# A change to a kernel

A Trainium2 kernel in Tile for eight cores. Each change is traced through the code before it is run; then its result is given, and at the end why.

## The inputs

From the reference program:

~~~python
D_MODEL = 1024
BATCH = 1
SEQ = 1024
DEPTH = 2
N_META = 16
D_CONV = 512
CONV_A_WIDTH = 3
DN_HEADS = 4
DN_HEAD_DIM = 128
DN_DIM = DN_HEADS * DN_HEAD_DIM
DN_CONV_WIDTH = 4
DN_CHUNK = 64
D_MIX = D_CONV + DN_DIM
IN_DIM = 3 * D_CONV + 4 * DN_DIM + 2 * DN_HEADS
SWA_HEADS = 16
SWA_KV_HEADS = 4
SWA_HEAD_DIM = 64
SWA_WINDOW = 128
SWA_BLOCK = 128
D_FF = 2816
FFN_CONV_WIDTH = 3
EPS = 1e-6
N_EVEN = (DEPTH + 1) // 2
N_ODD = DEPTH // 2
kernel_name = "hybrid_shortconv_gdn_swa_convffn_meta"
_drawn_inputs = setup_float32
def setup_float32(seed: int = 0) -> dict:
    key = jax.random.key(0)
    ks = jax.random.split(key, 24)
    nrm = lambda k, s, scale: jax.random.normal(k, s, jnp.float32) * scale
    gain = lambda k, s: 1.0 + 0.05 * jax.random.normal(k, s, jnp.float32)
    dt = jnp.exp(jax.random.uniform(ks[7], (N_EVEN, DN_HEADS), jnp.float32, np.log(1e-3), np.log(1e-1)))
    return {
        "x": nrm(ks[0], (BATCH, SEQ, D_MODEL), 1.0),
        "meta_tokens": nrm(ks[1], (N_META, D_MODEL), 1.0),
        "attn_norm_w": gain(ks[2], (DEPTH, D_MODEL)),
        "ffn_norm_w": gain(ks[3], (DEPTH, D_MODEL)),
        "mix_w_in": nrm(ks[4], (N_EVEN, D_MODEL, IN_DIM), D_MODEL ** -0.5),
        "conv_a_w": nrm(ks[5], (N_EVEN, CONV_A_WIDTH, D_CONV), CONV_A_WIDTH ** -0.5),
        "dn_conv_w": nrm(ks[6], (N_EVEN, DN_CONV_WIDTH, 3 * DN_DIM), DN_CONV_WIDTH ** -0.5),
        "dn_a_log": jnp.log(jax.random.uniform(ks[8], (N_EVEN, DN_HEADS), jnp.float32, 1.0, 16.0)),
        "dn_dt_bias": dt + jnp.log(-jnp.expm1(-dt)),
        "dn_norm_w": gain(ks[9], (N_EVEN, DN_HEAD_DIM)),
        "mix_w_out": nrm(ks[10], (N_EVEN, D_MIX, D_MODEL), D_MIX ** -0.5),
        "swa_wq": nrm(ks[11], (N_ODD, D_MODEL, SWA_HEADS * SWA_HEAD_DIM), D_MODEL ** -0.5),
        "swa_wk": nrm(ks[12], (N_ODD, D_MODEL, SWA_KV_HEADS * SWA_HEAD_DIM), D_MODEL ** -0.5),
        "swa_wv": nrm(ks[13], (N_ODD, D_MODEL, SWA_KV_HEADS * SWA_HEAD_DIM), D_MODEL ** -0.5),
        "swa_q_norm_w": gain(ks[14], (N_ODD, SWA_HEAD_DIM)),
        "swa_k_norm_w": gain(ks[15], (N_ODD, SWA_HEAD_DIM)),
        "swa_sinks": nrm(ks[16], (N_ODD, SWA_HEADS), 0.5),
        "swa_wo": nrm(ks[17], (N_ODD, SWA_HEADS * SWA_HEAD_DIM, D_MODEL), (SWA_HEADS * SWA_HEAD_DIM) ** -0.5),
        "ffn_w_up": nrm(ks[18], (DEPTH, D_MODEL, 2 * D_FF), D_MODEL ** -0.5),
        "ffn_conv_w": nrm(ks[19], (DEPTH, FFN_CONV_WIDTH, D_FF), FFN_CONV_WIDTH ** -0.5),
        "ffn_w_down": nrm(ks[20], (DEPTH, D_FF, D_MODEL), D_FF ** -0.5),
    }
def setup_float32(seed=0):
    import zlib
    import numpy as np
    out = dict(_drawn_inputs(seed))
    spreads = {}
    factors = {'swa_q_norm_w': 8.0, 'swa_k_norm_w': 8.0, 'swa_sinks': 8.0}
    for name, (base, spread) in spreads.items():
        noise = np.random.default_rng([zlib.crc32(name.encode()), seed]).standard_normal(out[name].shape)
        drawn = base * np.exp(spread * noise) if base else spread * noise
        out[name] = __import__('jax').numpy.asarray(drawn.astype(out[name].dtype))
    for name, factor in factors.items():
        out[name] = (out[name] * factor).astype(out[name].dtype)
    return out
def setup_inputs():
    return {k: jnp.asarray(v).astype(jnp.bfloat16) for k, v in setup_float32(0).items()}
~~~

## The kernel

This version passes the check below. Parts that the changes do not touch are left out, as marked.

~~~python
import numpy as np
import ml_dtypes
from concourse import mybir, bass
from concourse.libnrt import PhysicalAddress, get_dma_mask_from_physical, logical_to_physical_core_id
from concourse.kernels.custom_comms.operand import DstId, remote_transfer
BF = mybir.dt.bfloat16
F16 = mybir.dt.float16
F32 = mybir.dt.float32
AF = mybir.ActivationFunctionType
OP = mybir.AluOpType
GROUPS = [list(range(8))]
EPS = 1e-6
T = 520
C = 104
NCH = 5
HALO0 = 10
W0 = T + HALO0
HF = 8
EXT = 144
KW = 247
CAXES = ("core_b", "hbm")
NEG = -1e30
NSEM = 32
TW = (312, 208)
TO = (0, 312)
# ... lines 26 to 75 left out
def _flush(cc, locals_, keep):
    for n, e in enumerate(locals_):
        if e[1] and n < len(locals_) - keep:
            cc.wait_inc(e[0], e[1], block_collective=True, acquire_for_writing=e[2])
            e[1] = 0
# ... lines 81 to 94 left out
        order = sorted(range(len(todo)), key=lambda q: (todo[q][0] // 4 == me // 4))
# ... lines 96 to 110 left out
def kernel(tc, ins, outs):
# ... lines 112 to 114 left out
    d_triu = nc.inline_tensor(triu_np.reshape(128, -1), name="k_triu")
# ... lines 116 to 118 left out
    cc_ = pid % 4
    ss_ = pid // 4
    with tc.sbuf_pool(name="sb", bufs=1) as sb, tc.psum_pool(name="pp", bufs=1) as pp:
        stack = [sb]
        opened = {}
        def push(name):
            cm_ = tc.sbuf_pool(name=name, bufs=1, reuse_waits="tile")
            opened[name] = cm_
            stack.append(cm_.__enter__())
        def pop(name):
            stack.pop()
            opened[name].__exit__(None, None, None)
        def st(name, shape, dt=F16, **kw):
            return stack[-1].tile(shape, dt, name=name, **kw)
        def P2(name="p2"):
            return pp.tile([128, 2, 512], F32, name=name, tag="p2", bufs=3)
        def P1(name="p1", dt=F32):
            return pp.tile([128, 512 if dt == F32 else 1024], dt, name=name, tag="p1", bufs=2)
# ... lines 137 to 142 left out
        rR0 = [rBig[:, 8 * T:r1].rearrange("p (j m t) -> p j m t", j=3, m=2),
               rBig[:, r1:14 * T].rearrange("p (j m t) -> p j m t", j=3, m=2)]
        o1 = 14 * T + 8 * TW[0]
        rOp = [rBig[:, 14 * T:o1].bitcast(F16).rearrange("p (c i t) -> p c i t", c=4, i=2),
               rBig[:, o1:22 * T].bitcast(F16).rearrange("p (c i t) -> p c i t", c=4, i=2)]
        f1 = 8 * 3 * 256
        rF = [rBig[0:C, 0:f1].rearrange("p (r n f) -> p r n f", r=8, n=3),
              rBig[0:C, f1:f1 + 8 * 2 * 256].rearrange("p (r n f) -> p r n f", r=8, n=2)]
        hxp = [[st(f"hx{n}{b}", [128, 4, 2, TW[b]]) for b in range(2)] for n in range(2)]
        hxp.append(hxp[0])
        hq = [[st(f"hq{n}{b}", [4, TW[b]], F32) for b in range(2)] for n in range(3)]
        hext_n = [HF, EXT, HF]
        he = [st(f"he{n}", [128, 4, 2, hext_n[n]]) for n in range(3)]
        heq = [st(f"heq{n}", [4, hext_n[n]], F32) for n in range(3)]
        rR1 = [st(f"rR1{b}", [128, 3, 2, TW[b]], BF) for b in range(2)]
        rR = [rR0, [t[:] for t in rR1]]
        res = st("res", [128, 2, T], F32)
        id16 = st("id16", [128, 128])
        con = st("con", [128, 3 * 128 + 9 * C], BF)
        tri = st("tri", [128, 2, C], F32)
        sm = st("sm", [128, 2], F32)
        NR = 70
        pr = st("pr", [NR, 128], BF)
        pr2 = st("pr2", [NR, 128], BF)
        nc.gpsimd.memset(pr2[:], 0.0)
        prm = st("prm", [128, NR], F32)
        gsc = st("gsc", [C, 2], BF)
        snk = st("snk", [C, 4], BF)
        wout = st("wout", [128, 4, 2, 256], BF)
        wup = [st("wup0", [128, 8, 2, 704], BF), None]
        wdn = [st("wdn0", [128, 6, 4, 256], BF), None]
        onesF = st("onesF", [128, 128], F32)
        nc.gpsimd.memset(onesF[:], 1.0)
        mhalf = st("mhalf", [128, 1], F32)
        nc.gpsimd.memset(mhalf[:], -0.5)
        epc = st("epc", [128, 2], F32)
        nc.gpsimd.memset(epc[:, 0:1], EPS)
        nc.gpsimd.memset(epc[:, 1:2], 4 * EPS)
        ya = st("ya", [128, T], BF)
        ybp = [st(f"yb{b}", [128, 3 - b, C]) for b in range(2)]
# ... lines 183 to 185 left out
        win = st("win", [128, 8, 7, 128], BF)
        wba = st("wba", [128, 8, 2], BF)
        dgc = st("dgc", [128, 15, 128], BF)
        xr = st("xr", [106, 5, 256], BF)
# ... lines 190 to 192 left out
        push("pA1")
        x = ins["x"][0]
        meta = ins["meta_tokens"]
        dma = nc.sync.dma_start
        xt = st("xt", [106, 5, 1024], BF)
        fA = st("fA", [26, 1024], BF)
        fB = st("fB", [26, 1024], BF)
        nc.vector.memset(fA[:], 0.0)
        xc = bass.ds(cc_ * 256, 256)
        dma(out=xt[:, 1, :], in_=x[bass.ds(ss_ * 520 + 80, 106), :])
        dma(out=xt[:, 2, :], in_=x[bass.ds(ss_ * 520 + 186, 106), :])
        nc.scalar.dma_start(out=con[:], in_=d_const[:, :])
        dma(out=xt[:, 3, :], in_=x[bass.ds(ss_ * 520 + 292, 106), :])
        nc.gpsimd.memset(pr[:], 0.0)
        nc.scalar.dma_start(out=pr[0:8, :], in_=ins["attn_norm_w"][0].rearrange("(k p) -> k p", p=128))
        dma(out=xt[:, 4, :], in_=x[bass.ds(ss_ * 520 + 398, 106), :])
        dma(out=fB[:], in_=x[494:520, :])
        dma(out=fA[10:26, :], in_=meta[:, :])
        dma(out=xt[26:106, 0, :], in_=x[bass.ds(ss_ * 520, 80), :])
        dma(out=sm[:], in_=d_sm[bass.ds(pid * 128, 128), :])
        wi = ins["mix_w_in"][0]
        wiv = wi[:, 0:3584].rearrange("(k p) (g f) -> p k g f", p=128, g=7)
        def load_win(g):
            dma(out=win[:, :, g, :], in_=wiv[:, :, g, bass.ds(cc_ * 128, 128)])
        load_win(4)
        dma(out=pr[17:29, :],
            in_=ins["dn_conv_w"][0].rearrange("t (g f) -> g t f", g=3)[:, :, bass.ds(cc_ * 128, 128)])
        load_win(3)
        load_win(5)
        wbv = wi[:, 3584:3592].rearrange("(k p) (g f) -> p k g f", p=128, g=2)
        dma(out=wba[:, :, 0:1], in_=wbv[:, :, 0, bass.ds(cc_, 1)])
        dma(out=wba[:, :, 1:2], in_=wbv[:, :, 1, bass.ds(cc_, 1)])
        dma(out=tri[:].rearrange("p a b -> p (a b)"), in_=d_triu[:, :])
        ident = con[:, 0:128]
        blk = con[:, 128:256]
        ones = con[:, 256:384]
        cm = con[:, 384:].rearrange("p (n c) -> p n c", n=9)
        dma(out=gsc[:, 0:1], in_=ins["dn_a_log"][0:1, :].broadcast_to([C, 1]))
        dma(out=gsc[:, 1:2], in_=ins["dn_dt_bias"][0:1, :].broadcast_to([C, 1]))
        dma(out=pr[14:17, :], in_=ins["conv_a_w"][0])
        dma(out=pr[29:30, :], in_=ins["dn_norm_w"][:, :])
        for g in (0, 2, 1, 6):
            load_win(g)
        dma(out=xr[:, 1:5, :], in_=x[bass.ds(ss_ * 520 + 80, 424), xc].rearrange("(t p) d -> p t d", p=106))
        dma(out=xr[26:106, 0, :], in_=x[bass.ds(ss_ * 520, 80), xc])
        dma(out=fBr[:], in_=x[494:520, xc])
        dma(out=fAr[10:26, :], in_=meta[:, xc])
        wov = ins["mix_w_out"][0].rearrange("(i c p) d -> p c i d", p=128, i=2)
        for i in range(2):
            dma(out=wout[:, :, i, :], in_=wov[:, :, i, :])
        dma(out=pr2[8:10, :], in_=ins["ffn_norm_w"][0, bass.ds(cc_ * 256, 256)].rearrange("(k p) -> k p", p=128))
        dma(out=pr2[10:12, :], in_=ins["attn_norm_w"][1, bass.ds(cc_ * 256, 256)].rearrange("(k p) -> k p", p=128))
        dma(out=pr2[12:14, :], in_=ins["ffn_norm_w"][1, bass.ds(cc_ * 256, 256)].rearrange("(k p) -> k p", p=128))
        sd = dma
        for q in range(2):
            sd(out=pr2[30:31, 64 * q:64 * q + 64], in_=ins["swa_q_norm_w"][:, :])
            sd(out=pr2[31:32, 64 * q:64 * q + 64], in_=ins["swa_k_norm_w"][:, :])
        for l in range(2):
            for tp in range(3):
                r0 = 32 + 18 * l + 6 * tp
                sd(out=pr2[r0:r0 + 5, :], in_=ins["ffn_conv_w"][l, tp, 0:640].rearrange("(k p) -> k p", p=128))
                sd(out=pr2[r0 + 5:r0 + 6, 0:64], in_=ins["ffn_conv_w"][l, tp:tp + 1, 640:704])
        sd(out=snk[:], in_=ins["swa_sinks"][0:1, :].broadcast_to([C, 4]))
        def load_ffn(l):
            v = ins["ffn_w_up"][l].rearrange("(k p) (g f) -> p k g f", p=128, g=2)
            for k in range(8):
                dma(out=wup[l][:, k], in_=v[:, k, :, bass.ds(cc_ * 704, 704)])
            for q in range(4):
                col = ((pid + (1 + q)) % 4) * 256
                dma(out=wdn[l][:, 0:5, q, :],
                    in_=ins["ffn_w_down"][l, 0:640, bass.ds(col, 256)].rearrange("(k p) d -> p k d", p=128))
                dma(out=wdn[l][0:64, 5, q, :], in_=ins["ffn_w_down"][l, 640:704, bass.ds(col, 256)])
        load_ffn(0)
        with tc.collective(
            replica_groups=GROUPS,
            shared_outs=[rS[:], rBig[:]] + [t[:] for t in rR1 + hxp[0] + hxp[1] + hq[0] + hq[1] + hq[2] + he + heq],
            sems=2 * NSEM,
        ) as cc:
            sems = list(cc.sems)
            lsems = []
            def ag(src, dst_of, sem):
                return lambda r: [(4 * (r // 4) + j, 4, src, dst_of(r % 4), sem) for j in range(4)]
            V, A, PE, G = nc.vector, nc.scalar, nc.tensor, nc.gpsimd
            SL = [(n // 3, n % 3) for n in range(NCH)]
            BK = [(0, 0, 3), (1, 3, 2)]
            def v2(ap):
                return ap.rearrange("p (a b) -> p a b", a=2)
            def slot(p, n, w=C, rows=128):
                b, q = SL[n]
                return p[0:rows, b, w * q:w * q + w]
            def bank(p, b, cnt, w=C, rows=128):
                return p[0:rows, b, 0:w * cnt].rearrange("p (n c) -> p n c", n=cnt)
            def col_rsq(name, p, n, scale, eps):
                r = st(name, [C, n], F32)
                V.tensor_scalar(out=r[:], in0=p[0:C, 0:n], scalar1=scale, scalar2=eps, op0=OP.mult, op1=OP.add)
                G.tensor_tensor(out=r[:], in0=r[:], in1=mhalf[0:C, :].broadcast_to([C, n]), op=OP.pow)
                return r
            def diag_bcast(name, r, n):
                d = st(name, [C, n, C], F32, tag="dgb")
                V.tensor_tensor(out=d[:], in0=tri[0:C, 1:2, :].broadcast_to([C, n, C]),
                                in1=r[:, 0:n].unsqueeze(2).broadcast_to([C, n, C]), op=OP.mult)
                p = P2(name + "p")
                for j in range(n):
                    PE.matmul(slot(p, j), lhsT=onesF[0:C, :], rhs=d[:, j, :], start=True, stop=True)
                return p
            def rsq(o, i, scale, eps):
                e = {EPS: 0, 4 * EPS: 1}[eps]
                A.activation(o, i, AF.Sqrt, scale=scale, bias=epc[0:o.shape[0], e:e + 1])
                V.reciprocal(o, o)
# ... lines 302 to 326 left out
            ms.__enter__()
            def proj(g):
                p = P2(f"pj{g}")
                for hf in range(2):
                    for k in range(8):
                        PE.matmul(p[:, hf, 0:265], lhsT=win[:, k, g, :], rhs=hnT[:, k, 265 * hf:265 * hf + 265],
                                  start=(k == 0), stop=(k == 7))
                return p
            def projh(g, o, w):
                p = P1(f"ph{g}")
                for k in range(8):
                    PE.matmul(p[:, 0:w], lhsT=win[:, k, g, :], rhs=hnT[:, k, o:o + w], start=(k == 0), stop=(k == 7))
                return p
            def conv(src, q0, taps):
                p = P2("pcv")
                for hf in range(2):
                    for tp in range(taps):
                        o = HALO0 - (taps - 1) + tp + 260 * hf
                        PE.matmul(p[:, hf, 0:260], lhsT=dgc[:, q0 + tp, :], rhs=src[:, o:o + 260],
                                  start=(tp == 0), stop=(tp == taps - 1))
                return p
            def silu2(p, name):
                th = st(name + "_th", [128, T], F32, tag="th", bufs=2)
                A.activation(v2(th[:]), p[:, :, 0:260], AF.Tanh, scale=0.5)
                y = st(name, [128, T])
                V.scalar_tensor_tensor(out=v2(y[:]), in0=v2(th[:]), scalar=1.0, in1=p[:, :, 0:260], op0=OP.add, op1=OP.mult)
                return y
            def evac(p, name):
                pb = st(name + "_p", [128, W0], tag="cvp", bufs=3)
                A.activation(v2(pb[:]), p[:, :, 0:265], AF.Copy)
                return pb
            ptp = P1("ptp1", BF)
            PE.transpose(ptp[:, 0:30], pr[0:30, :], ident[0:30, 0:30])
            V.tensor_copy(prm[:, 14:30], ptp[:, 14:30])
            for q in (4, 5, 6, 7, 0, 1, 2, 3, 8, 9, 10, 11, 12, 13, 14):
                col = 17 + q if q < 12 else 14 + (q - 12)
                (V if q < 8 else G).tensor_scalar(out=dgc[:, q, :], in0=ident, scalar1=prm[:, col:col + 1], scalar2=None, op0=OP.mult)
            pj = proj(4)
            kp = evac(pj, "k")
            pj = proj(3)
            qp = evac(pj, "q")
            pba = P1("pba")
            for n in range(NCH):
                for k in range(8):
                    PE.matmul(pba[0:C, 2 * n:2 * n + 2], lhsT=hnT[:, k, HALO0 + C * n:HALO0 + C * n + C], rhs=wba[:, k, :],
                              start=(k == 0), stop=(k == 7))
            pk = conv(kp, 4, 4)
            ks = silu2(pk, "ks")
            ksq = st("ksq", [128, T], BF)
            V.tensor_tensor(out=ksq[:], in0=ks[:], in1=ks[:], op=OP.mult)
            pj = proj(5)
            vp = evac(pj, "v")
            ba = pba[0:C, 0:10].rearrange("p (n a) -> p n a", a=2)
            sc = st("sc", [C, 12, NCH], F32)
            beta, gg, dcol, edc, bw, kdl, ax, ex, xa, hb, nd = [sc[:, q, :] for q in range(11)]
            nea = st("nea", [C, 2], F32)
            A.activation(nea[:, 0:1], gsc[:, 0:1], AF.Exp)
            V.tensor_scalar(out=nea[:, 0:1], in0=nea[:, 0:1], scalar1=-1.0, scalar2=None, op0=OP.mult)
            V.tensor_copy(nea[:, 1:2], gsc[:, 1:2])
            V.tensor_scalar(out=xa, in0=ba[:, :, 1], scalar1=nea[:, 1:2], scalar2=None, op0=OP.add)
            V.scalar_tensor_tensor(out=ax, in0=xa, scalar=-1.0, in1=xa, op0=OP.mult, op1=OP.min)
            A.activation(ex, ax, AF.Exp)
            A.activation(beta, ba[:, :, 0], AF.Exp, scale=-1.0)
            pn = P1("pkn")
            for n in range(NCH):
                PE.matmul(pn[0:C, n:n + 1], lhsT=ksq[:, C * n:C * n + C], rhs=ones[:, 0:1], start=True, stop=True)
            rk = col_rsq("rk", pn, NCH, 1.0, 4 * EPS)
            pq = conv(qp, 0, 4)
            qs = silu2(pq, "qs")
            qsq = st("qsq", [128, T], BF)
            V.tensor_tensor(out=qsq[:], in0=qs[:], in1=qs[:], op=OP.mult)
            pv = conv(vp, 8, 4)
            vT = silu2(pv, "vT")
            A.activation(ex, ex, AF.Ln, bias=1.0)
            V.scalar_tensor_tensor(out=gg, in0=xa, scalar=0.0, in1=ex, op0=OP.max, op1=OP.add)
            V.tensor_scalar(out=gg, in0=gg, scalar1=nea[:, 0:1], scalar2=None, op0=OP.mult)
            V.tensor_scalar(out=beta, in0=beta, scalar1=1.0, scalar2=None, op0=OP.add)
            V.reciprocal(beta, beta)
            pkb = diag_bcast("dk", rk, NCH)
            kT = st("kT", [128, NCH, C])
            for b, f, cnt in BK:
                V.tensor_tensor(out=kT[:, f:f + cnt], in0=ks[:, C * f:C * (f + cnt)].rearrange("p (n c) -> p n c", n=cnt),
                                in1=bank(pkb, b, cnt), op=OP.mult)
            pdc = P1("pdc")
            PE.matmul(pdc[0:C, 0:NCH], lhsT=tri[0:C, 0, :], rhs=gg, start=True, stop=True)
            V.tensor_copy(dcol, pdc[0:C, 0:NCH])
            gbc = st("gbc", [C, 2, NCH, 128], F32)
            V.tensor_copy(gbc[:, 0], gg.unsqueeze(2).broadcast_to([C, NCH, 128]))
            V.tensor_copy(gbc[:, 1], beta.unsqueeze(2).broadcast_to([C, NCH, 128]))
            pdr = P2("pdr")
            for n in range(NCH):
                PE.matmul(slot(pdr, n), lhsT=gbc[:, 0, n, :], rhs=tri[0:C, 0, :], start=True, stop=True)
            pkk = P2("pkk")
            for n in range(NCH):
                PE.matmul(slot(pkk, n, rows=C), lhsT=kT[:, n, :], rhs=kT[:, n, :], start=True, stop=True)
            pbr = P2("pbr")
            for n in range(NCH):
                PE.matmul(slot(pbr, n), lhsT=gbc[:, 1, n, :], rhs=tri[0:C, 1, :], start=True, stop=True)
            dr = st("dr", [128, NCH, C], F32)
            for b, f, cnt in BK:
                V.tensor_copy(dr[:, f:f + cnt, :], bank(pdr, b, cnt))
            DT = st("DT", [C, NCH, C], F32)
            V.tensor_tensor(out=DT[:], in0=dr[0:C], in1=dcol.unsqueeze(2).broadcast_to([C, NCH, C]), op=OP.subtract)
            V.tensor_scalar(out=DT[:], in0=DT[:], scalar1=0.0, scalar2=None, op0=OP.min)
            A.activation(DT[:], DT[:], AF.Exp)
            DTi = st("DTi", [C, NCH, C])
            V.tensor_tensor(out=DTi[:], in0=DT[:], in1=cm[0:C, 0:1, :].broadcast_to([C, NCH, C]), op=OP.mult)
            Wm = st("Wm", [C, NCH, C])
            V.tensor_tensor(out=Wm[:], in0=DTi[:], in1=cm[0:C, 1:2, :].broadcast_to([C, NCH, C]), op=OP.mult)
            for b, f, cnt in BK:
                V.tensor_tensor(out=Wm[:, f:f + cnt], in0=Wm[:, f:f + cnt], in1=bank(pbr, b, cnt, rows=C), op=OP.mult)
            AT = st("AT", [C, NCH, C])
            for b, f, cnt in BK:
                V.tensor_tensor(out=AT[:, f:f + cnt], in0=bank(pkk, b, cnt, rows=C), in1=Wm[:, f:f + cnt], op=OP.mult)
            ATm = st("ATm", [C, 7, NCH, C])
            for q in range(7):
                e = V if q < 3 else G
                e.tensor_tensor(out=ATm[:, q], in0=AT[:], in1=cm[0:C, 2 + q:3 + q, :].broadcast_to([C, NCH, C]), op=OP.mult)
            idb = ident[0:C, 0:C].unsqueeze(1)
            Y = st("Y0", [C, NCH, C], tag="invY", bufs=2)
            V.tensor_tensor(out=Y[:], in0=idb.broadcast_to([C, NCH, C]), in1=ATm[:, 0], op=OP.subtract)
            A.activation(edc, dcol, AF.Exp)
            V.tensor_tensor(out=kdl, in0=dr[0:C, :, C - 1], in1=dcol, op=OP.subtract)
# ... lines 450 to 463 left out
            QK = st("QK", [C, NCH, C])
            qd = st("qd", [128, NCH, C])
            hold = {}
            def f_gi(hf):
                p = projh(0, 265 * hf, 265)
                A.activation(gi[:, 265 * hf:265 * hf + 265], p[:, 0:265], AF.Copy)
            def f_gh(hf):
                p = projh(2, 265 * hf, 265)
                V.tensor_tensor(out=gh[:, 265 * hf:265 * hf + 265], in0=gi[:, 265 * hf:265 * hf + 265], in1=p[:, 0:265], op=OP.mult)
            def f_ca(hf):
                p = P1("pca")
                for tp in range(3):
                    o = HALO0 - 2 + tp + 260 * hf
                    PE.matmul(p[:, 0:260], lhsT=dgc[:, 12 + tp, :], rhs=gh[:, o:o + 260], start=(tp == 0), stop=(tp == 2))
                A.activation(ca[:, 260 * hf:260 * hf + 260], p[:, 0:260], AF.Copy)
            def f_go(hf):
                p = projh(1, HALO0 + 260 * hf, 260)
                V.tensor_tensor(out=ya[:, 260 * hf:260 * hf + 260], in0=ca[:, 260 * hf:260 * hf + 260], in1=p[:, 0:260], op=OP.mult)
                if hf == 1:
                    _send(tc, cc, ag(ya[:], lambda c: rYa[:, c], sems[1]), lsems)
                    cc.wait_inc(sems[1], 16, expected_ns=4500, acquire=[rYa])
            def f_z(hf):
                sl = slice(260 * hf, 260 * hf + 260)
                p = projh(6, HALO0 + 260 * hf, 260)
                th = st("zth", [128, 260], F32, tag="zth", bufs=2)
                A.activation(th[:], p[:, 0:260], AF.Tanh, scale=0.5)
                V.scalar_tensor_tensor(out=z2[:, sl], in0=th[:], scalar=1.0, in1=p[:, 0:260], op0=OP.add, op1=OP.mult)
                V.tensor_scalar(out=z2[:, sl], in0=z2[:, sl], scalar1=hw[:], scalar2=None, op0=OP.mult)
            def f_q1():
                pn = P1("pqn")
                for n in range(NCH):
                    PE.matmul(pn[0:C, n:n + 1], lhsT=qsq[:, C * n:C * n + C], rhs=ones[:, 0:1], start=True, stop=True)
                hold["rq"] = col_rsq("rq", pn, NCH, 128.0, 512 * EPS)
# ... lines 497 to 507 left out
            def f_tk():
                ptk = P1("ptk", F16)
                for n in range(NCH):
                    PE.transpose(ptk[0:C, 128 * n:128 * n + 128], kT[:, n, :], id16[:])
                ptk3 = ptk[0:C, 0:640].rearrange("p (n d) -> p n d", n=NCH)
                V.tensor_tensor(out=vk[:, :, 128:256], in0=ptk3, in1=bw.unsqueeze(2).broadcast_to([C, NCH, 128]), op=OP.mult)
                V.tensor_tensor(out=kd[:], in0=ptk3, in1=kdl.unsqueeze(2).broadcast_to([C, NCH, 128]), op=OP.mult)
            def f_tv():
                ptv = P1("ptv", F16)
                for n in range(NCH):
                    PE.transpose(ptv[0:C, 128 * n:128 * n + 128], vT[:, C * n:C * n + C], id16[:])
                V.tensor_tensor(out=vk[:, :, 0:128], in0=ptv[0:C, 0:640].rearrange("p (n d) -> p n d", n=NCH),
                                in1=hb.unsqueeze(2).broadcast_to([C, NCH, 128]), op=OP.mult)
# ... lines 521 to 531 left out
            def filler(n=1):
                for _ in range(n):
                    if fill:
                        fill.pop(0)()
            filler(4)
            X = st("X0", [C, NCH, C], tag="invX", bufs=2)
# ... lines 538 to 542 left out
            for q in range(1, 7):
                pP = P2("pP")
                R = st(f"R{q}", [C, NCH, C], tag="invR", bufs=2)
# ... lines 546 to 551 left out
                if q < 6:
# ... lines 553 to 558 left out
                    X = Xn
# ... lines 560 to 565 left out
                Y = Yn
                filler(1)
            uw = st("uw", [C, NCH, 256])
            MT = st("MT", [128, NCH, 128])
            SP = st("SP", [128, NCH, 256])
# ... lines 571 to 587 left out
            GT = st("GT", [128, NCH, C])
            pG = P2("pG")
            def g_out(n):
                PE.matmul(slot(pG, n), lhsT=uw[:, n, 128:256], rhs=QK[:, n, :], start=True, stop=True)
# ... lines 592 to 612 left out
            RT = st("RT", [128, NCH, C])
# ... lines 614 to 637 left out
            for b, f, cnt in BK:
                A.activation(osq[:, f:f + cnt], bank(pO, b, cnt), AF.Square)
                V.tensor_tensor(out=zo[:, f:f + cnt], in0=z3[:, f:f + cnt], in1=bank(pO, b, cnt), op=OP.mult)
            pn = P1("pon")
            for n in range(NCH):
                PE.matmul(pn[0:C, n:n + 1], lhsT=osq[:, n, :], rhs=ones[:, 0:1], start=True, stop=True)
            ro = col_rsq("ro", pn, NCH, 1.0 / 128, EPS)
            pob = diag_bcast("dob", ro, NCH)
            for b, f, cnt in BK:
                V.tensor_tensor(out=ybp[b][:], in0=zo[:, f:f + cnt], in1=bank(pob, b, cnt), op=OP.mult)
                _send(tc, cc, ag(ybp[b][:].rearrange("p a b -> p (a b)"), lambda c, b=b: rYp[b][:, c], sems[2 + b]), lsems)
                cc.wait_inc(sems[2 + b], 16, expected_ns=4500, acquire=[rYp[b]])
            ms.__exit__(None, None, None)
# ... lines 651 to 653 left out
            wq = st("wq", [128, 8, 256], BF)
            dma(out=wq[:], in_=ins["swa_wq"][0].rearrange("(k p) f -> p k f", p=128))
            wkk = st("wkk", [128, 8, 128], BF)
            dma(out=wkk[:, :, 0:64], in_=ins["swa_wk"][0].rearrange("(k p) f -> p k f", p=128))
            dma(out=wkk[:, :, 64:128], in_=ins["swa_wk"][0].rearrange("(k p) f -> p k f", p=128))
            wv = st("wv", [128, 8, 64], BF)
            dma(out=wv[:], in_=ins["swa_wv"][0].rearrange("(k p) f -> p k f", p=128))
            amt = st("amt", [C, NCH, KW], BF)
            dma(out=amt[:].rearrange("p a b -> p (a b)"), in_=d_am[bass.ds(pid * C, C), :])
            wo = st("wo", [128, 4, 2, 256], BF)
            dma(out=wo[:].rearrange("p c i d -> p (c i) d"), in_=ins["swa_wo"][0].rearrange("(k p) d -> p k d", p=128))
            wup[1] = st("wup1", [128, 8, 2, 704], BF)
            wdn[1] = st("wdn1", [128, 6, 4, 256], BF)
            load_ffn(1)
            ENG_PE = {mybir.EngineType.PE, mybir.EngineType.Pool}
            ms = tc.manual_schedule(engines=ENG_PE)
            ms.__enter__()
            def recv(sem, cnt, aps):
                cc.wait_inc(sem, cnt, expected_ns=4500, acquire=aps)
            class Gather:
                def __init__(self, idx, wcol, sg):
                    self.idx, self.wcol, self.sg = idx, wcol, sg
                    self.H, self.E, self.n = hxp[idx], he[idx], hext_n[idx]
                    self.rbc = st(f"rbc{idx}", [128, self.n + T], tag="rbc")
                    self.hs = [st(f"hs{idx}{b}", [128, 2, TW[b]], tag=f"hs{b}") for b in range(2)]
                    self.ex = st(f"hse{idx}", [128, 2, self.n])
                    self.rowe = st(f"rowe{idx}", [1, self.n], F32)
                    self.rows = [st(f"row{idx}{b}", [1, TW[b]], F32) for b in range(2)]
                def piece(self, b, p):
                    idx, sg, n = self.idx, self.sg, self.n
                    w, sl = TW[b], slice(TO[b], TO[b] + TW[b])
                    hs, row = self.hs[b], self.rows[b]
                    sq = st(f"hsq{idx}{b}", [128, 2, w], BF, tag=f"hsq{b}")
                    for m in range(2):
                        V.tensor_tensor(out=res[:, m, sl], in0=res[:, m, sl], in1=p[:, m, 0:w], op=OP.add)
                        A.activation(sq[:, m, :], res[:, m, sl], AF.Square)
                        V.tensor_scalar(out=hs[:, m, :], in0=res[:, m, sl], scalar1=prm[:, self.wcol + m:self.wcol + m + 1],
                                        scalar2=None, op0=OP.mult)
                    if b == 1:
# ... lines 693 to 714 left out
                def rstd(self, kind):
                    idx, n = self.idx, self.n
                    if kind < 2:
                        src, o = hq[idx][kind], n + TO[kind]
                        ch = [(C * j, C) for j in range(TW[kind] // C)]
                    else:
                        src, o = heq[idx], 0
                        ch = [(0, HF)] if n == HF else [(0, C), (C, n - C)]
                    k = len(ch)
                    pc = P1("pc")
                    r = st(f"rr{idx}", [C, 3], F32, tag="rr", bufs=3)
                    if kind == 2:
                        V.memset(r[:], 1.0)
                    for j, (q, w) in enumerate(ch):
                        PE.matmul(pc[0:w, j:j + 1], lhsT=src[:, q:q + w], rhs=onesF[0:4, 0:1], start=True, stop=True)
                    if kind < 2:
                        V.tensor_scalar(out=r[:, 0:k], in0=pc[0:C, 0:k], scalar1=1.0 / 1024, scalar2=EPS, op0=OP.mult, op1=OP.add)
                    else:
                        for j, (q, w) in enumerate(ch):
                            V.tensor_scalar(out=r[0:w, j:j + 1], in0=pc[0:w, j:j + 1], scalar1=1.0 / 1024, scalar2=EPS, op0=OP.mult, op1=OP.add)
                    G.tensor_tensor(out=r[:, 0:k], in0=r[:, 0:k], in1=mhalf[0:C, :].broadcast_to([C, k]), op=OP.pow)
                    d = st(f"dr{idx}", [C, 3, C], F32, tag="dgr", bufs=3)
                    V.tensor_tensor(out=d[:, 0:k], in0=tri[0:C, 1:2, :].broadcast_to([C, k, C]),
                                    in1=r[:, 0:k].unsqueeze(2).broadcast_to([C, k, C]), op=OP.mult)
                    return d, ch, o
                def rstd_b(self, kind, part):
                    d, ch, o = part
                    k = len(ch)
                    p = P1("pbc")
                    tot = ch[-1][0] + ch[-1][1]
                    if kind < 2:
                        PE.matmul(p[:, 0:tot], lhsT=onesF[0:C, :], rhs=d[:, 0:k].rearrange("p n c -> p (n c)"), start=True, stop=True)
                    else:
                        for j, (q, w) in enumerate(ch):
                            PE.matmul(p[:, q:q + w], lhsT=onesF[0:w, :], rhs=d[0:w, j, 0:w], start=True, stop=True)
                    A.activation(self.rbc[:, o:o + tot], p[:, 0:tot], AF.Copy)
                def mm(self, p, M, lhs_of, b):
                    for c in range(4):
                        for i in range(2):
                            PE.matmul(p[0:M, b, 0:TW[b]], lhsT=lhs_of(2 * c + i), rhs=self.H[b][:, c, i, :],
                                      start=(c == 0 and i == 0), stop=(c == 3 and i == 1))
                def mme(self, p, M, lhs_of):
                    for c in range(4):
                        for i in range(2):
                            PE.matmul(p, lhsT=lhs_of(2 * c + i), rhs=self.E[:, c, i, :],
                                      start=(c == 0 and i == 0), stop=(c == 3 and i == 1))
            def ffn(l, g, sr_, on_piece):
                rbc = g.rbc
                wu, wd = wup[l], wdn[l]
                cw = 32 + 18 * l
                act = st(f"act{l}", [128, 6, T], tag="act")
                gsh = st(f"gsh{l}", [128, 6, HF])
                MM = [128] * 5 + [64]
                lo = {(m, q): (lambda k, m=m, q=q: wu[:, k, q, 128 * m:128 * m + MM[m]]) for m in range(6) for q in range(2)}
                order = [(0, 0), (1, 0), (2, 0), (0, 1), (3, 0), (1, 1), (4, 0), (2, 1), (5, 0), (3, 1), (4, 1), (5, 1)]
                pss = [P2("pup") for _ in range(3)]
                for q in range(3):
                    g.mm(pss[q], 128, lo[order[q]], 0)
                ra = g.rstd(0)
                for q in range(3):
                    g.mm(pss[q], 128, lo[order[q]], 1)
                g.rstd_b(0, ra)
                ra = [None, g.rstd(1), None]
                srs = {}
                def gate(m, p):
                    M = MM[m]
                    gs = st("gs", [128, HF + T], tag="gs", bufs=3)
                    for b in range(2):
                        A.activation(gs[0:M, HF + TO[b]:HF + TO[b] + TW[b]], p[0:M, b, 0:TW[b]], AF.Copy)
                    return gs
                def gate2(m, gs):
                    M = MM[m]
                    V.tensor_copy(gs[0:M, 0:HF], gsh[0:M, m, :])
                    V.tensor_tensor(out=gs[0:M, HF:], in0=gs[0:M, HF:], in1=rbc[0:M, HF:], op=OP.mult)
                    cv = st("cv", [128, T], F32, tag="cv", bufs=2)
                    V.tensor_scalar(out=cv[0:M], in0=gs[0:M, HF:HF + T], scalar1=prm[0:M, cw + 12 + m:cw + 13 + m], scalar2=None, op0=OP.mult)
                    V.scalar_tensor_tensor(out=cv[0:M], in0=gs[0:M, HF - 1:HF - 1 + T], scalar=prm[0:M, cw + 6 + m:cw + 7 + m], in1=cv[0:M],
                                           op0=OP.mult, op1=OP.add)
                    V.scalar_tensor_tensor(out=cv[0:M], in0=gs[0:M, HF - 2:HF - 2 + T], scalar=prm[0:M, cw + m:cw + m + 1], in1=cv[0:M],
                                           op0=OP.mult, op1=OP.add)
                    sg = st("sg", [128, T], tag="sg", bufs=2)
                    A.activation(sg[0:M], cv[0:M], AF.Silu)
                    sr = st("sr", [128, T], tag="sr", bufs=3)
                    srs[m] = sr
                    G.tensor_tensor(out=sr[0:M], in0=sg[0:M], in1=rbc[0:M, HF:], op=OP.mult)
                gss = [gate(m, pss[m]) for m in range(3)]
                ph = P1("ph")
                for q in range(3, 12):
                    m, kind = order[q]
                    p = P2("pup")
                    g.mm(p, MM[m], lo[order[q]], 0)
                    g.mm(p, MM[m], lo[order[q]], 1)
                    if q == 3:
                        g.rstd_b(1, ra[1])
                        ra[2] = g.rstd(2)
                        for mm_ in range(6):
                            g.mme(ph[0:MM[mm_], HF * mm_:HF * mm_ + HF], MM[mm_], lo[(mm_, 0)])
                        g.rstd_b(2, ra[2])
                        V.tensor_scalar(out=rbc[:, 0:HF], in0=rbc[:, 0:HF], scalar1=sm[:, 0:1], scalar2=None, op0=OP.mult)
                        V.tensor_tensor(out=gsh[:, 0:5], in0=ph[:, 0:5 * HF].rearrange("p (m h) -> p m h", m=5),
                                        in1=rbc[:, 0:HF].unsqueeze(1).broadcast_to([128, 5, HF]), op=OP.mult)
                        V.tensor_tensor(out=gsh[0:64, 5], in0=ph[0:64, 5 * HF:6 * HF], in1=rbc[0:64, 0:HF], op=OP.mult)
                        for m_ in range(3):
                            gate2(m_, gss[m_])
                    if kind == 0:
                        gate2(m, gate(m, p))
                    else:
                        M = MM[m]
                        for b in range(2):
                            sl = slice(TO[b], TO[b] + TW[b])
                            V.tensor_tensor(out=act[0:M, m, sl], in0=srs[m][0:M, sl], in1=p[0:M, b, 0:TW[b]], op=OP.mult)
                own = {}
                def down(b, j):
                    w, sl = TW[b], slice(TO[b], TO[b] + TW[b])
                    p = P2("pdn")
                    for m in range(2):
                        for k in range(6):
                            K = MM[k]
                            PE.matmul(p[:, m, 0:w], lhsT=wd[0:K, k, j, 128 * m:128 * m + 128], rhs=act[0:K, k, sl],
                                      start=(k == 0), stop=(k == 5 and j < 3))
                    if j == 3:
                        own[b] = p
                        return
                    pt = st(f"pt{l}{b}{j}", [128, 2, w], BF, tag=f"pt{b}{j}")
                    if j % 2:
                        V.tensor_copy(pt[:], p[:, :, 0:w])
                    else:
                        A.activation(pt[:], p[:, :, 0:w], AF.Copy)
                    _send(tc, cc, lambda r: [(4 * (r // 4) + (r % 4 + 1 + j) % 4, 16, pt[:], rR[l][b][:, j], sr_[3 * b + j])], lsems)
                    recv(sr_[3 * b + j], 16, [rR[l][b][:, j]])
                def fin(b):
                    for j in range(3):
                        for m in range(2):
                            PE.matmul(own[b][:, m, 0:TW[b]], lhsT=ident, rhs=rR[l][b][:, j, m, :], start=False, stop=(j == 2))
                    on_piece(b, own[b])
                for j in range(4):
# ... lines 851 to 856 left out
            g0 = Gather(0, 8, sems[4:8])
            ps = [P2("po0"), P2("po1")]
            def oproj(p, wt, b, parts, first, last):
                for m in range(2):
                    for q, (c, i, ap) in enumerate(parts):
                        PE.matmul(p[:, m, 0:TW[b]], lhsT=wt[:, c, i, 128 * m:128 * m + 128], rhs=ap,
                                  start=(first and q == 0), stop=(last and q == len(parts) - 1))
# ... lines 864 to 919 left out
            KC = [(0, 104), (104, 40)] + [(EXT + C * j, C) for j in range(NCH)]
# ... lines 921 to 981 left out
            def vtr(t):
                p = P1("pvt", F16)
                PE.transpose(p[:, 0:64], vw[:, t, 0:128], id16[0:64, 0:64])
                PE.transpose(p[0:119, 64:128], vw[:, t, 128:KW], id16[0:64, 0:64])
                V.tensor_copy(vt[:, t, 0, :], p[:, 0:64])
                V.tensor_copy(vt[0:119, t, 1, :], p[0:119, 64:128])
            def pv(t, Pm, dg):
                ppt = P2("ppt")
                for h in range(4):
# ... lines 991 to 1017 left out
            def m_den(mx):
                V.tensor_tensor(out=mx[:, 4], in0=mx[:, 3], in1=mx[:, 2], op=OP.add)
                V.reciprocal(mx[:, 4], mx[:, 4])
                dg = st("dg", [C, 4, C], tag="dg", bufs=2)
                V.tensor_tensor(out=dg[:], in0=idb.broadcast_to([C, 4, C]), in1=mx[:, 4].unsqueeze(2).broadcast_to([C, 4, C]), op=OP.mult)
                return dg
# ... lines 1024 to 1096 left out
~~~

## The check

Each version is built for the chip and then run in the instruction-level simulator with its race detector on. The run must end, and the outputs must be finite and agree with the reference within bounds. A version can fail by a data race, a semaphore race, a deadlock, NaN or inf, wrong values, a read of memory that it has not written, or a refusal by the build. The simulator fills memory that was never written with NaN and refuses most reads of bytes that still belong to an earlier tile. Tile gives a tile its slot at its first write; tiles of one tag take their slots in the order in which the code first writes them, while other ready work may be reordered; a deadlock over slots is found when the kernel is built. The race detector takes semaphore waits and drains, with what follows from them, as order. Queue order serves between TensorE's matmuls and transposes, except in the row-tile case below; on another engine it does not order a compute instruction's write after an earlier compute instruction's read, whatever the distance. It also counts as data races, when nothing orders them, two engines on one PSUM bank and 32-partition quadrant, reads included; two matmuls from different row tiles of one tiling mode into one bank and quadrant; and two Pool instructions in which different Q7 cores both read or both write the same 16 partitions, the cores being counted from each operand's start partition. A wait on an engine's compute instruction covers its earlier compute instructions. Most reads of SBUF or PSUM bytes last written under another tensor's name are refused, padding included.

## Change 1, to the kernel above

~~~diff
--- before.py
+++ after.py
@@ -169,7 +169,7 @@
         gsc = st("gsc", [C, 2], BF)
         snk = st("snk", [C, 4], BF)
         wout = st("wout", [128, 4, 2, 256], BF)
-        wup = [st("wup0", [128, 8, 2, 704], BF), None]
+        wup = [st("wup0", [128, 8, 1408], BF), None]
         wdn = [st("wdn0", [128, 6, 4, 256], BF), None]
         onesF = st("onesF", [128, 128], F32)
         nc.gpsimd.memset(onesF[:], 1.0)
@@ -214,21 +214,21 @@
         wiv = wi[:, 0:3584].rearrange("(k p) (g f) -> p k g f", p=128, g=7)
         def load_win(g):
             dma(out=win[:, :, g, :], in_=wiv[:, :, g, bass.ds(cc_ * 128, 128)])
+        wbv = wi[:, 3584:3592].rearrange("(k p) (g f) -> p k g f", p=128, g=2)
+        dma(out=wba[:, :, 0:1], in_=wbv[:, :, 0, bass.ds(cc_, 1)])
+        dma(out=wba[:, :, 1:2], in_=wbv[:, :, 1, bass.ds(cc_, 1)])
         load_win(4)
+        dma(out=gsc[:, 0:1], in_=ins["dn_a_log"][0:1, :].broadcast_to([C, 1]))
+        dma(out=gsc[:, 1:2], in_=ins["dn_dt_bias"][0:1, :].broadcast_to([C, 1]))
+        dma(out=tri[:].rearrange("p a b -> p (a b)"), in_=d_triu[:, :])
         dma(out=pr[17:29, :],
             in_=ins["dn_conv_w"][0].rearrange("t (g f) -> g t f", g=3)[:, :, bass.ds(cc_ * 128, 128)])
         load_win(3)
         load_win(5)
-        wbv = wi[:, 3584:3592].rearrange("(k p) (g f) -> p k g f", p=128, g=2)
-        dma(out=wba[:, :, 0:1], in_=wbv[:, :, 0, bass.ds(cc_, 1)])
-        dma(out=wba[:, :, 1:2], in_=wbv[:, :, 1, bass.ds(cc_, 1)])
-        dma(out=tri[:].rearrange("p a b -> p (a b)"), in_=d_triu[:, :])
         ident = con[:, 0:128]
         blk = con[:, 128:256]
         ones = con[:, 256:384]
         cm = con[:, 384:].rearrange("p (n c) -> p n c", n=9)
-        dma(out=gsc[:, 0:1], in_=ins["dn_a_log"][0:1, :].broadcast_to([C, 1]))
-        dma(out=gsc[:, 1:2], in_=ins["dn_dt_bias"][0:1, :].broadcast_to([C, 1]))
         dma(out=pr[14:17, :], in_=ins["conv_a_w"][0])
         dma(out=pr[29:30, :], in_=ins["dn_norm_w"][:, :])
         for g in (0, 2, 1, 6):
@@ -255,13 +255,15 @@
         sd(out=snk[:], in_=ins["swa_sinks"][0:1, :].broadcast_to([C, 4]))
         def load_ffn(l):
             v = ins["ffn_w_up"][l].rearrange("(k p) (g f) -> p k g f", p=128, g=2)
-            for k in range(8):
-                dma(out=wup[l][:, k], in_=v[:, k, :, bass.ds(cc_ * 704, 704)])
+            for k in (0, 4):
+                dma(out=wup[l][:, k:k + 4, 0:704], in_=v[:, k:k + 4, 0, bass.ds(cc_ * 704, 704)])
+                dma(out=wup[l][:, k:k + 4, 768:1408], in_=v[:, k:k + 4, 1, bass.ds(cc_ * 704, 640)])
+            dma(out=wup[l][:, :, 704:768], in_=v[:, :, 1, bass.ds(cc_ * 704 + 640, 64)])
             for q in range(4):
                 col = ((pid + (1 + q)) % 4) * 256
                 dma(out=wdn[l][:, 0:5, q, :],
                     in_=ins["ffn_w_down"][l, 0:640, bass.ds(col, 256)].rearrange("(k p) d -> p k d", p=128))
-                dma(out=wdn[l][0:64, 5, q, :], in_=ins["ffn_w_down"][l, 640:704, bass.ds(col, 256)])
+                dma(out=wdn[l][64:128, 5, q, :], in_=ins["ffn_w_down"][l, 640:704, bass.ds(col, 256)])
         load_ffn(0)
         with tc.collective(
             replica_groups=GROUPS,
@@ -361,21 +363,11 @@
             for q in (4, 5, 6, 7, 0, 1, 2, 3, 8, 9, 10, 11, 12, 13, 14):
                 col = 17 + q if q < 12 else 14 + (q - 12)
                 (V if q < 8 else G).tensor_scalar(out=dgc[:, q, :], in0=ident, scalar1=prm[:, col:col + 1], scalar2=None, op0=OP.mult)
-            pj = proj(4)
-            kp = evac(pj, "k")
-            pj = proj(3)
-            qp = evac(pj, "q")
             pba = P1("pba")
             for n in range(NCH):
                 for k in range(8):
                     PE.matmul(pba[0:C, 2 * n:2 * n + 2], lhsT=hnT[:, k, HALO0 + C * n:HALO0 + C * n + C], rhs=wba[:, k, :],
                               start=(k == 0), stop=(k == 7))
-            pk = conv(kp, 4, 4)
-            ks = silu2(pk, "ks")
-            ksq = st("ksq", [128, T], BF)
-            V.tensor_tensor(out=ksq[:], in0=ks[:], in1=ks[:], op=OP.mult)
-            pj = proj(5)
-            vp = evac(pj, "v")
             ba = pba[0:C, 0:10].rearrange("p (n a) -> p n a", a=2)
             sc = st("sc", [C, 12, NCH], F32)
             beta, gg, dcol, edc, bw, kdl, ax, ex, xa, hb, nd = [sc[:, q, :] for q in range(11)]
@@ -387,38 +379,30 @@
             V.scalar_tensor_tensor(out=ax, in0=xa, scalar=-1.0, in1=xa, op0=OP.mult, op1=OP.min)
             A.activation(ex, ax, AF.Exp)
             A.activation(beta, ba[:, :, 0], AF.Exp, scale=-1.0)
-            pn = P1("pkn")
-            for n in range(NCH):
-                PE.matmul(pn[0:C, n:n + 1], lhsT=ksq[:, C * n:C * n + C], rhs=ones[:, 0:1], start=True, stop=True)
-            rk = col_rsq("rk", pn, NCH, 1.0, 4 * EPS)
-            pq = conv(qp, 0, 4)
-            qs = silu2(pq, "qs")
-            qsq = st("qsq", [128, T], BF)
-            V.tensor_tensor(out=qsq[:], in0=qs[:], in1=qs[:], op=OP.mult)
-            pv = conv(vp, 8, 4)
-            vT = silu2(pv, "vT")
             A.activation(ex, ex, AF.Ln, bias=1.0)
             V.scalar_tensor_tensor(out=gg, in0=xa, scalar=0.0, in1=ex, op0=OP.max, op1=OP.add)
             V.tensor_scalar(out=gg, in0=gg, scalar1=nea[:, 0:1], scalar2=None, op0=OP.mult)
             V.tensor_scalar(out=beta, in0=beta, scalar1=1.0, scalar2=None, op0=OP.add)
             V.reciprocal(beta, beta)
-            pkb = diag_bcast("dk", rk, NCH)
-            kT = st("kT", [128, NCH, C])
-            for b, f, cnt in BK:
-                V.tensor_tensor(out=kT[:, f:f + cnt], in0=ks[:, C * f:C * (f + cnt)].rearrange("p (n c) -> p n c", n=cnt),
-                                in1=bank(pkb, b, cnt), op=OP.mult)
+            pj = proj(4)
+            kp = evac(pj, "k")
+            pj = proj(3)
+            qp = evac(pj, "q")
             pdc = P1("pdc")
             PE.matmul(pdc[0:C, 0:NCH], lhsT=tri[0:C, 0, :], rhs=gg, start=True, stop=True)
             V.tensor_copy(dcol, pdc[0:C, 0:NCH])
             gbc = st("gbc", [C, 2, NCH, 128], F32)
             V.tensor_copy(gbc[:, 0], gg.unsqueeze(2).broadcast_to([C, NCH, 128]))
             V.tensor_copy(gbc[:, 1], beta.unsqueeze(2).broadcast_to([C, NCH, 128]))
+            pk = conv(kp, 4, 4)
+            ks = silu2(pk, "ks")
             pdr = P2("pdr")
             for n in range(NCH):
                 PE.matmul(slot(pdr, n), lhsT=gbc[:, 0, n, :], rhs=tri[0:C, 0, :], start=True, stop=True)
-            pkk = P2("pkk")
-            for n in range(NCH):
-                PE.matmul(slot(pkk, n, rows=C), lhsT=kT[:, n, :], rhs=kT[:, n, :], start=True, stop=True)
+            ksq = st("ksq", [128, T], BF)
+            V.tensor_tensor(out=ksq[:], in0=ks[:], in1=ks[:], op=OP.mult)
+            pj = proj(5)
+            vp = evac(pj, "v")
             pbr = P2("pbr")
             for n in range(NCH):
                 PE.matmul(slot(pbr, n), lhsT=gbc[:, 1, n, :], rhs=tri[0:C, 1, :], start=True, stop=True)
@@ -435,6 +419,24 @@
             V.tensor_tensor(out=Wm[:], in0=DTi[:], in1=cm[0:C, 1:2, :].broadcast_to([C, NCH, C]), op=OP.mult)
             for b, f, cnt in BK:
                 V.tensor_tensor(out=Wm[:, f:f + cnt], in0=Wm[:, f:f + cnt], in1=bank(pbr, b, cnt, rows=C), op=OP.mult)
+            pn = P1("pkn")
+            for n in range(NCH):
+                PE.matmul(pn[0:C, n:n + 1], lhsT=ksq[:, C * n:C * n + C], rhs=ones[:, 0:1], start=True, stop=True)
+            rk = col_rsq("rk", pn, NCH, 1.0, 4 * EPS)
+            pq = conv(qp, 0, 4)
+            qs = silu2(pq, "qs")
+            qsq = st("qsq", [128, T], BF)
+            V.tensor_tensor(out=qsq[:], in0=qs[:], in1=qs[:], op=OP.mult)
+            pv = conv(vp, 8, 4)
+            vT = silu2(pv, "vT")
+            pkb = diag_bcast("dk", rk, NCH)
+            kT = st("kT", [128, NCH, C])
+            for b, f, cnt in BK:
+                V.tensor_tensor(out=kT[:, f:f + cnt], in0=ks[:, C * f:C * (f + cnt)].rearrange("p (n c) -> p n c", n=cnt),
+                                in1=bank(pkb, b, cnt), op=OP.mult)
+            pkk = P2("pkk")
+            for n in range(NCH):
+                PE.matmul(slot(pkk, n, rows=C), lhsT=kT[:, n, :], rhs=kT[:, n, :], start=True, stop=True)
             AT = st("AT", [C, NCH, C])
             for b, f, cnt in BK:
                 V.tensor_tensor(out=AT[:, f:f + cnt], in0=bank(pkk, b, cnt, rows=C), in1=Wm[:, f:f + cnt], op=OP.mult)
@@ -662,7 +664,7 @@
             dma(out=amt[:].rearrange("p a b -> p (a b)"), in_=d_am[bass.ds(pid * C, C), :])
             wo = st("wo", [128, 4, 2, 256], BF)
             dma(out=wo[:].rearrange("p c i d -> p (c i) d"), in_=ins["swa_wo"][0].rearrange("(k p) d -> p k d", p=128))
-            wup[1] = st("wup1", [128, 8, 2, 704], BF)
+            wup[1] = st("wup1", [128, 8, 1408], BF)
             wdn[1] = st("wdn1", [128, 6, 4, 256], BF)
             load_ffn(1)
             ENG_PE = {mybir.EngineType.PE, mybir.EngineType.Pool}
@@ -764,9 +766,11 @@
                 cw = 32 + 18 * l
                 act = st(f"act{l}", [128, 6, T], tag="act")
                 gsh = st(f"gsh{l}", [128, 6, HF])
-                MM = [128] * 5 + [64]
-                lo = {(m, q): (lambda k, m=m, q=q: wu[:, k, q, 128 * m:128 * m + MM[m]]) for m in range(6) for q in range(2)}
-                order = [(0, 0), (1, 0), (2, 0), (0, 1), (3, 0), (1, 1), (4, 0), (2, 1), (5, 0), (3, 1), (4, 1), (5, 1)]
+                MM = [128] * 6
+                lo = {(m, q): (lambda k, m=m, q=q: wu[:, k, 768 * q + 128 * m:768 * q + 128 * m + 128]) for m in range(6) for q in range(2)}
+                lo[(5, 0)] = lambda k: wu[:, k, 640:768]
+                lo[(5, 2)] = lambda k: wu[:, k, 640:704]
+                order = [(0, 0), (1, 0), (2, 0), (0, 1), (5, 0), (3, 0), (1, 1), (4, 0), (2, 1), (3, 1), (4, 1)]
                 pss = [P2("pup") for _ in range(3)]
                 for q in range(3):
                     g.mm(pss[q], 128, lo[order[q]], 0)
@@ -776,14 +780,19 @@
                 g.rstd_b(0, ra)
                 ra = [None, g.rstd(1), None]
                 srs = {}
+                vraw = st(f"vraw{l}", [128, T])
                 def gate(m, p):
-                    M = MM[m]
+                    M = 128 if m < 5 else 64
                     gs = st("gs", [128, HF + T], tag="gs", bufs=3)
+                    if m == 5:
+                        for b in range(2):
+                            A.activation(vraw[64:128, TO[b]:TO[b] + TW[b]], p[64:128, b, 0:TW[b]], AF.Copy)
                     for b in range(2):
                         A.activation(gs[0:M, HF + TO[b]:HF + TO[b] + TW[b]], p[0:M, b, 0:TW[b]], AF.Copy)
                     return gs
                 def gate2(m, gs):
-                    M = MM[m]
+                    M = 128 if m < 5 else 64
+                    o = slice(0, 128) if m < 5 else slice(64, 128)
                     V.tensor_copy(gs[0:M, 0:HF], gsh[0:M, m, :])
                     V.tensor_tensor(out=gs[0:M, HF:], in0=gs[0:M, HF:], in1=rbc[0:M, HF:], op=OP.mult)
                     cv = st("cv", [128, T], F32, tag="cv", bufs=2)
@@ -793,13 +802,15 @@
                     V.scalar_tensor_tensor(out=cv[0:M], in0=gs[0:M, HF - 2:HF - 2 + T], scalar=prm[0:M, cw + m:cw + m + 1], in1=cv[0:M],
                                            op0=OP.mult, op1=OP.add)
                     sg = st("sg", [128, T], tag="sg", bufs=2)
-                    A.activation(sg[0:M], cv[0:M], AF.Silu)
+                    A.activation(sg[o], cv[0:M], AF.Silu)
                     sr = st("sr", [128, T], tag="sr", bufs=3)
                     srs[m] = sr
-                    G.tensor_tensor(out=sr[0:M], in0=sg[0:M], in1=rbc[0:M, HF:], op=OP.mult)
+                    G.tensor_tensor(out=sr[o], in0=sg[o], in1=rbc[o, HF:], op=OP.mult)
+                    if m == 5:
+                        V.tensor_tensor(out=act[o, 5, :], in0=sr[o], in1=vraw[o], op=OP.mult)
                 gss = [gate(m, pss[m]) for m in range(3)]
                 ph = P1("ph")
-                for q in range(3, 12):
+                for q in range(3, 11):
                     m, kind = order[q]
                     p = P2("pup")
                     g.mm(p, MM[m], lo[order[q]], 0)
@@ -808,7 +819,8 @@
                         g.rstd_b(1, ra[1])
                         ra[2] = g.rstd(2)
                         for mm_ in range(6):
-                            g.mme(ph[0:MM[mm_], HF * mm_:HF * mm_ + HF], MM[mm_], lo[(mm_, 0)])
+                            M = 128 if mm_ < 5 else 64
+                            g.mme(ph[0:M, HF * mm_:HF * mm_ + HF], M, lo[(mm_, 0 if mm_ < 5 else 2)])
                         g.rstd_b(2, ra[2])
                         V.tensor_scalar(out=rbc[:, 0:HF], in0=rbc[:, 0:HF], scalar1=sm[:, 0:1], scalar2=None, op0=OP.mult)
                         V.tensor_tensor(out=gsh[:, 0:5], in0=ph[:, 0:5 * HF].rearrange("p (m h) -> p m h", m=5),
@@ -829,8 +841,8 @@
                     p = P2("pdn")
                     for m in range(2):
                         for k in range(6):
-                            K = MM[k]
-                            PE.matmul(p[:, m, 0:w], lhsT=wd[0:K, k, j, 128 * m:128 * m + 128], rhs=act[0:K, k, sl],
+                            o = slice(0, 128) if k < 5 else slice(64, 128)
+                            PE.matmul(p[:, m, 0:w], lhsT=wd[o, k, j, 128 * m:128 * m + 128], rhs=act[o, k, sl],
                                       start=(k == 0), stop=(k == 5 and j < 3))
                     if j == 3:
                         own[b] = p
~~~

### Trace

1. Hunks in order.
 - `wup0` becomes [128, 8, 1408], the same bytes flattened.
 - The DMAs for `wba`, `gsc` and `tri` move earlier.
 - `load_ffn` splits each up-projection load: gate at columns 0:704, the last 64 value columns at 704:768, the other 640 value columns at 768:1408. The `wdn` tail moves to partitions 64:128.
 - The delta-net projections are reordered (tags p1 bufs 2, p2 bufs 3, th, cvp, dgb).
 - `wup1` takes the same new shape.
 - `ffn` gets a new `MM`, `lo` and `order`, and a new tile `vraw{l}`.
 - `gate` and `gate2` handle m=5 through partitions 64:128, with the product written into `act[64:128, 5]`.
 - The loop runs to 11, the halo pass uses `lo[(5, 2)]`, and `down` uses rows 64:128 for k=5.

2. Moved DMAs. `wbv` is now defined before both of its uses. `tri`, `gsc` and `wba` are separate tiles with no earlier writer. `pr[17:29]` still follows the memset of `pr`. Closed.

3. Does the new weight layout hold the right columns? With k=0, `wup[:, 0:4, 0:704]` matches `v[:, 0:4, 0, 704 columns]`. 768:1408 is 640 columns, matching `ds(cc_*704, 640)`. 704:768 is 64 columns from `cc_*704+640`; for core 3 it ends at 2112+704 = 2816, the width of the group. For m=0, q=1 the slice is 768:896, which is value columns 0:128; for m=4 it is 1280:1408, ending exactly at the row. `lo[(5, 0)]` is 640:768, gate 640:704 followed by value 640:704. `lo[(5, 1)]` would lie past the row, but `order` lacks it and the lambda is never called. All 1408 columns are written.

4. Reordered projections, tag p1 (2 slots). The order is ptp1, pba, pdc, pkn. pdc follows the read of ptp1 by `V.tensor_copy(prm[:, 14:30], ...)`. pkn needs the slot of pba, last read by the `xa` and `beta` operations above it. No consumer stands behind its waiter.

5. Tag p2 (3 slots). The order is proj4, proj3, conv k, pdr, proj5, pbr, conv q, conv v, pkb, pkk.
 - pdr takes a slot after `evac(pj, "k")`, and proj5 after the evacuation of q.
 - pbr follows `silu2(pk, "ks")`, which reads pk last.
 - conv q follows the `dr` copies, conv v follows the evacuation of v, and pkb follows the multiply of `Wm` by pbr.
 - pkk follows `silu2(pq, "qs")`.
 Each release precedes its waiter in code order, so the suspicion of a slot deadlock closes.

6. Values read in the moved code. `gg` and `beta` are finished before `gbc` and `pdc` read them. `dcol` is copied before `DT`. `ks` precedes `ksq`, which precedes pkn and `rk`, then pkb, `kT` and pkk. cvp has 3 slots for k, q and v; th keeps the order ks, qs, vT. No read moved above its writer.

7. m=5 in PSUM. `g.mm(p, MM[m], ...)` now writes all 128 rows for (5, 0): rows 0:64 gate, 64:128 value. `gate` copies `p[64:128]` to `vraw[64:128]` for b=0 (0:312) and b=1 (312:520), so all 520 columns are written. `gs[0:64]` takes the gate. Both reads are on ScalarE, so no two engines read that bank.

8. `gate2(5)`. M=64; `gsh[0:64, 5]` is written from `ph[0:64, 40:48]`, and the matching `mme` uses `lo[(5, 2)]`, 64 columns. `prm[0:64]` holds the taps. `A.activation(sg[o], cv[0:M], AF.Silu)` reads partitions 0:64 and writes 64:128; both have 64 partitions and start on a quadrant. The Trainium skill does not say that ScalarE forbids different start partitions. `rbc` has all 128 rows written by `rstd_b`. `act[o, 5, :]` is `sr[o]` times `vraw[o]`, which is the old product. Values agree.

9. `down`. For k=5, lhsT is `wd[64:128, 5]` and rhs is `act[64:128, 5]`, both loaded or written under those names; rows 0:64 are not read. K=64 at start 64 is a legal tile position. Is there a row-tile race in bank m? The other matmuls of the group have K=128, a different tiling mode, and within a group only row tile 64 of the 64-row mode appears. The stated rule speaks of different row tiles of one mode, so it is not met.

10. sr slots (3). sr0, sr1 and sr2 are written at q=3 and `act` for (0, 1) reads sr0. At q=4 sr5 takes that slot. At q=5 sr3 needs a slot: sr5 is already read by the `act[o, 5]` multiply, so one is free. A wait on slot 1 would also end, since `act` for (1, 1) does not need sr3. There is no cycle. `vraw` adds 1040 bytes per layer; the total cannot be formed from the printed lines.

11. The Pool instruction `G.tensor_tensor(out=sr[o], in0=sg[o], in1=rbc[o, HF:], op=OP.mult)` with o = 64:128. Every other printed Pool compute starts at partition 0. By the check's counting, core 0 here serves 64:80, up to core 3 serving 112:128. For m=2 the same statement has o = 0:128, so cores 4 to 7 serve 64:128. Both read `rbc[64:128, HF:]`: the same partitions and the same bytes, with different cores. The Trainium skill's GPSIMD page says that consecutive Pool instructions are not a barrier between Q7 cores. Is there a wait between sr2 and sr5?

12. Waits that reach sr5:
 - Its sr slot was sr0's. The reader is `act` for (0, 1) on VectorE, which waited on the Pool instruction of sr0 only.
 - Its input sg5 is in a tag of 2 slots: sg0 slot 0, sg1 slot 1, sg2 slot 0, sg5 slot 1. The ScalarE write of sg5 therefore waits for the Pool read of sg1, that is sr1.
 - cv, gs and `vraw` have only VectorE or ScalarE accessors.
 - The first VectorE reader of sr2 is `act` for (2, 1), four loop trips later.
 So sr0 and sr1 are ordered before sr5, but sr2 is not. Two reads give Tile no dependency, hence no semaphore. On the other side, sr3 either reuses the slot of sr5 after VectorE read it or waits for a later VectorE instruction; that pair looks ordered.

13. Does a pair of reads count? The check names two Pool instructions in which different Q7 cores both read or both write the same 16 partitions. sr2 and sr5 fit it: both read rbc partitions 64:128, cores 4 to 7 against 0 to 3. The writes into different sr slots also lie on those partitions. Nothing printed orders the pair, and it occurs in the first call of `ffn`.

14. Weighing. Layout, values, slots and PSUM use close. The remaining doubts are the 1040 added bytes per layer and the ScalarE partition shift, neither shown to fail. The one fault that follows from the lines is the Pool pair sr2 and sr5 over `rbc[64:128]`, with no wait between them. The forecast is a data race, tempered by the harmless nature of a pair of reads.

Verdict before the run: it fails with a data race (chance of passing: 39 in 100).

### Result

The version passed the check.

## Why change 1 passed

A near version was refused by the build:

~~~text
AssertionError: matmul: the stationary operand (lhsT) lowers to [[11264, 128], [704, 2], [1, 64]], which must be a [K, M] pattern with exactly one free dimension (got 3 dims including the partition dim); slice or rearrange lhsT so its free dims merge (the compiler back end: "RHS AP can only have one free dimension")
~~~

From that version to this one:

~~~diff
--- before.py
+++ after.py
@@ -170,5 +170,5 @@
         snk = st("snk", [C, 4], BF)
         wout = st("wout", [128, 4, 2, 256], BF)
-        wup = [st("wup0", [128, 8, 2, 704], BF), None]
+        wup = [st("wup0", [128, 8, 1408], BF), None]
         wdn = [st("wdn0", [128, 6, 4, 256], BF), None]
         onesF = st("onesF", [128, 128], F32)
@@ -256,6 +256,8 @@
         def load_ffn(l):
             v = ins["ffn_w_up"][l].rearrange("(k p) (g f) -> p k g f", p=128, g=2)
-            for k in range(8):
-                dma(out=wup[l][:, k], in_=v[:, k, :, bass.ds(cc_ * 704, 704)])
+            for k in (0, 4):
+                dma(out=wup[l][:, k:k + 4, 0:704], in_=v[:, k:k + 4, 0, bass.ds(cc_ * 704, 704)])
+                dma(out=wup[l][:, k:k + 4, 768:1408], in_=v[:, k:k + 4, 1, bass.ds(cc_ * 704, 640)])
+            dma(out=wup[l][:, :, 704:768], in_=v[:, :, 1, bass.ds(cc_ * 704 + 640, 64)])
             for q in range(4):
                 col = ((pid + (1 + q)) % 4) * 256
@@ -663,5 +665,5 @@
             wo = st("wo", [128, 4, 2, 256], BF)
             dma(out=wo[:].rearrange("p c i d -> p (c i) d"), in_=ins["swa_wo"][0].rearrange("(k p) d -> p k d", p=128))
-            wup[1] = st("wup1", [128, 8, 2, 704], BF)
+            wup[1] = st("wup1", [128, 8, 1408], BF)
             wdn[1] = st("wdn1", [128, 6, 4, 256], BF)
             load_ffn(1)
@@ -766,7 +768,7 @@
                 gsh = st(f"gsh{l}", [128, 6, HF])
                 MM = [128] * 6
-                lo = {(m, q): (lambda k, m=m, q=q: wu[:, k, q, 128 * m:128 * m + MM[m]]) for m in range(6) for q in range(2)}
-                lo[(5, 0)] = lambda k: wu[:, k, :, 640:704]
-                lo[(5, 2)] = lambda k: wu[:, k, 0, 640:704]
+                lo = {(m, q): (lambda k, m=m, q=q: wu[:, k, 768 * q + 128 * m:768 * q + 128 * m + 128]) for m in range(6) for q in range(2)}
+                lo[(5, 0)] = lambda k: wu[:, k, 640:768]
+                lo[(5, 2)] = lambda k: wu[:, k, 640:704]
                 order = [(0, 0), (1, 0), (2, 0), (0, 1), (5, 0), (3, 0), (1, 1), (4, 0), (2, 1), (3, 1), (4, 1)]
                 pss = [P2("pup") for _ in range(3)]
~~~

The place where the near version broke was the stationary operand for the combined m=5 tile, which joins 64 gate columns and 64 value columns. The near version used `lo[(5, 0)] = lambda k: wu[:, k, :, 640:704]` on a [128, 8, 2, 704] tile. Its message gives [[11264, 128], [704, 2], [1, 64]]: two runs of 64, 704 apart, which cannot merge. The rule comes from the message: lhsT has exactly one free dimension.

Here `load_ffn` puts value columns 640:704 at 704:768, beside gate columns 640:704. `wu[:, k, 640:768]` is therefore one run of 128. The remaining 640 value columns fill 768:1408, and `768 * q + 128 * m` addresses them. `order` omits (5, 1), whose slice would pass the row's end.

PSUM rows 64:128 then hold the value half. `vraw`, `sg`, `sr`, `act` and the `wdn` tail all use those rows, so the K=64 matmul in `down` reads only written bytes.

The run reported no race on the Pool pair sr2 and sr5. The printed lines show no wait between them, so whether a wait was generated or the pair was not counted stays open. The simulator pass does not settle that pair for a chip (not run).

The trace in hindsight. Step 12 went wrong in stating "but sr2 is not" and "Two reads give Tile no dependency, hence no semaphore" as facts. It also fixed sg5 in slot 1, while the lines give only `bufs=2`; in the slot of sg2 the write of sg5 would have waited for the Pool read of sg2, that is sr2. Step 13's "Nothing printed orders the pair" is true of the printed lines, but step 14 took it for a race. The core overlap is real: with start 0, cores 4 to 7 read `rbc[64:128]` in sr2; with start 64, cores 0 to 3 read it in sr5. That Tile adds no wait for such a pair was assumed. Tile generates its semaphores itself, and no printed line shows that it leaves out this case, so the absence of a visible wait did not prove a race. Step 14 should have left it as a possibility.

Step 3 checked the columns of `lo[(5, 0)]` but not that 640:768 is a single free dimension, the point the near version failed on. That could be read from the slice.

The recount of the p1, p2 and sr slots, the 1408 columns and the 1040 bytes per `vraw` holds.

To carry over. When one matmul joins columns from two weight groups, check that lhsT is a single free run and that load, slice and the consumers' partitions follow the new layout. Under Tile, a missing visible wait between two Pool reads does not by itself establish a race.
